# A change to a kernel

A Trainium2 kernel in raw Bass. Each change is traced through the code before it is run; then its result is given, and at the end why.

## The inputs

From the reference program:

~~~python
D_MODEL = 1024
BATCH = 1
SEQ = 1024
DEPTH = 1
CTX_LEN = 256
GRID_W = 64
MIX_WIDTH = D_MODEL
HY_WIDTH = MIX_WIDTH // 2
HG_WIDTH = MIX_WIDTH - HY_WIDTH
HG_HEADS = 4
HG_HEAD_DIM = HG_WIDTH // HG_HEADS
HY_ORDER = 2
HY_SHORT = 3
HY_BANDS = 16
HY_POS_DIM = 2 * HY_BANDS + 1
HY_FILTER_HIDDEN = 64
HY_DECAY_TARGET = 1e-2
HY_FAST_DECAY = 0.3
HY_SLOW_DECAY = 1.5
HY_WINDOW_SHIFT = 0.05
CHUNK = 64
N_EXPERTS = 16
CAPACITY_FACTOR = 2
EXPERT_FF = 2 * D_MODEL
IN_COLS = 3 * HY_WIDTH + 5 * HG_WIDTH
EPS = 1e-6
DEPTH_2 = 2
MIX_W = D_MODEL
FOURIER_W = MIX_W // 4
FOURIER_GROUPS = 4
FOURIER_GD = FOURIER_W // FOURIER_GROUPS
POOL_W = MIX_W // 4
POOL_WINDOWS = (2, 4, 8, 16)
POOL_GD = POOL_W // len(POOL_WINDOWS)
ATTN_W = MIX_W - FOURIER_W - POOL_W
QK_DIM = 64
V_DIM = 2 * QK_DIM
N_HEADS = ATTN_W // V_DIM
QK_W = N_HEADS * 2 * QK_DIM
Q_BLOCK = 128
ROPE_THETA = 10000.0
A_OFF = 0
B_OFF = A_OFF + FOURIER_W
Q_OFF = B_OFF + POOL_W
K_OFF = Q_OFF + QK_W
def setup_inputs(seed=0):
    out = dict(first_inputs(seed))
    for name, value in second_inputs(seed + 1).items():
        if name != "x":
            out[name + "_2"] = value
    return out
def setup_inputs(seed=0):
    import zlib
    import numpy as np
    out = dict(_drawn_inputs(seed))
    spreads = {}
    factors = {'ctx': 8.0,
     'c_ctx': 8.0,
     'hy_conv_b': 5.138,
     'hy_pos_b1': 3.801,
     'hy_freq1': 8.0,
     'hy_pos_b2': 3.218,
     'hy_freq2': 8.0,
     'hy_norm_g': 5.101,
     'hg_lb': 5.534,
     'hg_norm_g': 7.145,
     'norm2_g': 4.88,
     'ctx_2': 2.706,
     'norm_g_2': 4.217,
     'qk_norm_g_2': 8.0,
     'lam_vecs_2': 8.0,
     'subln_g_2': 7.177}
    for name, (base, spread) in spreads.items():
        noise = np.random.default_rng([zlib.crc32(name.encode()), seed]).standard_normal(out[name].shape)
        drawn = base * np.exp(spread * noise) if base else spread * noise
        out[name] = jnp.asarray(drawn.astype(out[name].dtype))
    for name, factor in factors.items():
        out[name] = (out[name] * factor).astype(out[name].dtype)
    return out
~~~

## The kernel

This version passes the check below. Parts that the changes do not touch are left out, as marked.

~~~python
import math
from contextlib import ExitStack, contextmanager
import concourse.bass as bass
import numpy as np
from concourse import mybir
F32 = mybir.dt.float32
F32R = mybir.dt.float32r
BF16 = mybir.dt.bfloat16
U32 = mybir.dt.uint32
ALU = mybir.AluOpType
ACT = mybir.ActivationFunctionType
AX = mybir.AxisListType.X
P = 128
D = 1024
KD = D // P
SEQ = 1024
NT = SEQ // P
CTX = 256
NC_ = CTX // P
TOK = SEQ + CTX
BANK = 512
GRID = 64
EPS = 1e-6
HY = 512
# ... lines 25 to 41 left out
        self.sem, self.n = sem, 0
# ... lines 43 to 48 left out
        self.sem, self.base = sem, 0
    def at(self, k):
        return self.base + 16 * k
    def close(self, k):
        self.base += 16 * k
class Core:
    def __init__(self, nc, io, tap):
        self.nc, self.io, self.tap = nc, io, tap
# ... lines 57 to 61 left out
        self.load = [Lane(self.sem(f"load_done_{i}")) for i in range(12)]
# ... lines 63 to 76 left out
        self.core, self.nc, self.name = core, core.nc, name
# ... lines 78 to 82 left out
    def sb(self, name, shape, dt=F32):
        return self.stack.enter_context(self.nc.sbuf_tensor(f"{self.name}_{name}", shape, dt))
# ... lines 85 to 88 left out
        core = self.core
# ... lines 90 to 93 left out
    def dma_sem(self, name):
        return self.core.sem(f"{self.name}_{name}")
    @contextmanager
    def block(self):
        core = self.core
        mine, core.used_sems = core.used_sems, []
# ... lines 100 to 114 left out
        self.high, self.low = st.sb(name + "_high", shape, F32R), st.sb(name + "_low", shape, F32R)
# ... lines 116 to 122 left out
    at, n = {}, 0
    for name, k in vec:
        at[name] = n
# ... lines 126 to 133 left out
def stage_mods(core, ahead_w, ahead_x):
    nc, io = core.nc, core.io
# ... lines 136 to 138 left out
    with Stage(core, "mods") as st:
# ... lines 140 to 143 left out
        raw = [st.sb(f"raw{i}", [P, KD, BANK]) for i in range(RING)]
# ... lines 145 to 152 left out
        high, low = st.sem("high"), st.sem("low")
        halves = [slice(0, KD // 2), slice(KD // 2, KD)]
# ... lines 155 to 161 left out
        with st.block() as block:
# ... lines 163 to 204 left out
            def _(act):
                act.wait_ge(cols_copied, 1)
                core.act(act, nc.scalar.activation(silu_all[:, :], core.col_a[:, 0:32], ACT.Silu))
                nc.scalar.activation(silu.high[:, :], silu_all[:, :], ACT.Copy).then_inc(silu_done, 1)
                act.wait_ge(cols_copied, 2)
                nc.scalar.activation(lbe[:, :, :], lbd[:, :, :], ACT.Exp).then_inc(mods_done, 1)
                for i in range(len(groups)):
# ... lines 212 to 214 left out
                    for c in halves:
                        nc.scalar.activation(w[i % RP].high[:, c, :], raw[i][:, c, :], ACT.Copy).then_inc(high, 1)
# ... lines 217 to 267 left out
class Vectors:
# ... lines 269 to 271 left out
        self.core, self.nc = core, core.nc
        self.jobs = [("col", g) for g in self.COLS] + [("row", g) for g in self.ROWS] + [("late", i) for i in range(LATE_EARLY)]
        self.N, self.NC, self.NR = len(self.jobs), len(self.COLS), len(self.ROWS)
        self.raw = [st.sb(f"vec{i}", [P, KD // 2, BANK]) for i in range(self.SLOTS)]
# ... lines 276 to 290 left out
        j, half = divmod(h, 2)
# ... lines 292 to 299 left out
    def load_biases(self, sp):
        for to, g in self.bias_of:
            sp.dma_start(to, self.core.io["ada_b"][0][g * BANK:(g + 2) * BANK].partition_broadcast(2)).then_inc(self.biases, 16)
    def add(self, dve, q):
        j, c = divmod(q, self.STEPS)
        kind, _ = self.jobs[j]
# ... lines 306 to 327 left out
        kind, _ = self.jobs[j]
# ... lines 329 to 349 left out
        core, c0 = self.core, 4 * self.COLS[0]
# ... lines 351 to 367 left out
    def copy(self, act, j):
# ... lines 369 to 371 left out
        self.nc.scalar.activation(self.rows[r % 2], self.row_bank[r % 2][0:2, :], ACT.Copy).then_inc(self.copied, 1)
    def store(self, sp, j):
        r = j - self.NC
        kind, g = self.jobs[j]
        if kind == "row":
            sp.wait_ge(self.biased, r + 1)
            to = self.core.mod_rows[0][:, g * BANK:(g + 1) * BANK]
        else:
            sp.wait_ge(self.copied, r - self.NR + 1)
            to = late_rows(self.core, g)
        sp.dma_start(to, self.rows[r % 2]).then_inc(self.kept[r % 2].sem, 16)
# ... lines 383 to 385 left out
    def close(self):
        for r in range(2):
            self.kept[r].close((self.N - self.NC) // 2)
class NextRows:
    STEPS, SLOTS, FINISH = 4, 4, 5
    def __init__(self, core, st, x, whole, spent, staged, banks):
        self.core, self.nc = core, core.nc
        self.N = len(LATE) - LATE_MID
        self.raw = [t.rearrange("p (k n) -> p k n", n=BANK) for t in x]
# ... lines 395 to 397 left out
        self.high, self.low = ([t[:, 4 * v:4 * v + 4, :].rearrange("p h t -> p (h t)") for v in range(2)] for t in staged)
# ... lines 399 to 408 left out
    def split_high(self, act, j):
# ... lines 410 to 412 left out
        for v in range(2):
            self.nc.scalar.activation(self.high[v], self.acc[j % 2][v], ACT.Copy).then_inc(self.highs, 1)
# ... lines 415 to 445 left out
    def finish(self, pe, j):
# ... lines 447 to 450 left out
        to = self.bank[j % 2][0:2, :]
# ... lines 452 to 457 left out
    def copy(self, act, j):
# ... lines 459 to 463 left out
        self.nc.scalar.activation(self.rows[j % 2], self.bank[j % 2][0:2, :], ACT.Copy).then_inc(self.copied, 1)
# ... lines 465 to 473 left out
        self.core, self.nc = core, core.nc
# ... lines 475 to 479 left out
        io = self.core.io
# ... lines 481 to 503 left out
        for part in (TWO_PI_HI, TWO_PI_LO):
# ... lines 505 to 512 left out
class LateMods:
    RING, ROWS, N = 2, 2, LATE_MID
    def __init__(self, core, st, rows):
        self.core, self.nc = core, core.nc
        self.raw = [st.sb(f"raw{i}", [P, KD, BANK]) for i in range(self.RING)]
# ... lines 518 to 535 left out
    def copy(self, act, j):
# ... lines 537 to 539 left out
        self.nc.scalar.activation(self.rows[j % self.ROWS][:, :], self.bank[j % 2][0:2, :], ACT.Copy).then_inc(self.copied, 1)
# ... lines 541 to 547 left out
    def close(self):
        for r in range(self.RING):
            self.lane[r].close(len(range(r, self.N - LATE_EARLY, self.RING)))
        for r in range(self.ROWS):
            self.kept[r].close(len(range(r, self.N - LATE_EARLY, self.ROWS)))
def stage_front(core, name, segs, order, groups, rope=None, space=None, late=None, given=None, follow=False, mod=None,
                ahead=None, filter_inputs=None, vectors=False):
    nc, io = core.nc, core.io
# ... lines 556 to 564 left out
    for i, (g, _) in enumerate(jobs):
# ... lines 566 to 579 left out
    RX, RS, NB, KP = 4, 6, 4, 4
    with Stage(core, name) as st:
# ... lines 582 to 604 left out
        (rms_done, xn_done, turned, out_a, out_v, split, done, copied_a, copied_v, high, low, w_free) = (
            st.sem(k) for k in ("rms", "xn", "turned", "out_a", "out_v", "split", "product", "copied_a", "copied_v",
                                "high", "low", "w_free"))
# ... lines 608 to 657 left out
        with st.block() as block:
# ... lines 659 to 739 left out
            def _(pool):
                def low_of(t):
                    for half, moved in enumerate((out_a, out_v)):
                        pool.wait_ge(moved, t + 1)
                        c = slice(4 * half, 4 * half + 4)
                        hi, lo = (v[:, c, tiles[t][3]] for v in (hT.high, hT.low))
                        nc.gpsimd.tensor_tensor(lo, whole[t % 2][:, c, :], hi.bitcast(F32), ALU.subtract).then_inc(split, 1)
# ... lines 747 to 762 left out
                def part(b):
# ... lines 764 to 806 left out
            def _(act):
# ... lines 808 to 814 left out
                def measure(t):
                    if rescaled_tile(t):
                        act.wait_ge(rescaled, t - FIRST + 1)
                        src, to = x2[t % 2], x[t % RX][:, :]
                    else:
                        x_loaded(act, t)
                        src, to = x[t % RX][:, :], passed
# ... lines 822 to 824 left out
                def modulate(t):
# ... lines 826 to 833 left out
                    nc.scalar.activation(hT.high[:, 0:4, at], whole[t % 2][:, 0:4, :], ACT.Copy).then_inc(out_a, 1)
                def split_high(g, k):
# ... lines 836 to 841 left out
                    nc.scalar.activation(w.high[:, k, :], raw[:, k, :], ACT.Copy).then_inc(high, 1)
                def evacuate(i):
# ... lines 844 to 847 left out
                    nc.scalar.activation(out[o % RS][:, 0:m], bank[i % NB][:, 0:m], ACT.Copy).then_inc(copied_a, 1)
# ... lines 849 to 859 left out
                def place(c):
                    if c >= 2:
                        act.wait_ge(core.hstore[RS + c % 2].sem, core.hstore[RS + c % 2].at(stores_of(c % 2, c)))
                    for v in range(units[c + 1] - units[c]):
# ... lines 864 to 866 left out
                        if v < 2:
                            nc.scalar.activation(staged[c % 2][0][:, 4 * v:4 * v + 4, :], src, ACT.Copy).then_inc(rplaced, 1)
                        else:
                            nc.scalar.activation(staged[c % 2][1][0:QK, 0:HM:2, :], src[0:QK, :, :], ACT.Copy)
                            nc.scalar.activation(staged[c % 2][1][QK:P, 1:HM:2, :], src[QK:P, :, :], ACT.Copy).then_inc(rplaced, 1)
                def key_high(b):
# ... lines 873 to 875 left out
                    nc.scalar.activation(stacked[b % 2].bitcast(F32R), y[b % 2].unsqueeze(2).to_broadcast([P, HM, 2, QK]),
                                         ACT.Copy).then_inc(keyed, 1)
# ... lines 878 to 1140 left out
        self.raw = [rest[:, i * SEQ:(i + 1) * SEQ] for i in range(HY_RAW)]
# ... lines 1142 to 1151 left out
    raw, lane = hyena_raw(core, i)
# ... lines 1153 to 1155 left out
    nc, raw = core.nc, hyena_raw(core, i)[0]
# ... lines 1157 to 1161 left out
def hyena_fold(core, n, tile, natural):
    half = SEQ // 2
    add, sub = core.hyena_start.fold[n % 2]
    lo, hi = tile[:, 1:half], tile[:, SEQ - 1:half:-1] if natural else tile[:, half + 1:SEQ]
# ... lines 1166 to 1169 left out
def stage_filter(core, name="filter"):
    nc, io = core.nc, core.io
    HF = NT // 2
    RS = 6
    with Stage(core, name) as st:
# ... lines 1175 to 1179 left out
        w_high, w_low = (st.sb(k, [P, 2, 2, HY], F32R) for k in ("w_high", "w_low"))
# ... lines 1181 to 1193 left out
        core.hyena_start = start = HyenaStart(core)
# ... lines 1195 to 1197 left out
        with st.block() as block:
# ... lines 1199 to 1266 left out
            def _(act):
                act.wait_ge(core.load[8].sem, core.load[8].at(2))
                nc.scalar.activation(wave_high[HFF:P, :], wave[HFF:P, :], ACT.Copy).then_inc(high, 1)
                nc.scalar.activation(hs[0:HFF, :], wave[0:HFF, :], ACT.Copy).then_inc(high, 1)
                for o in range(2):
                    act.wait_ge(wfold, o + 1)
                    nc.scalar.activation(w_high[:, o, :, :], w_fold[:, o, :, :], ACT.Copy).then_inc(whigh, 1)
# ... lines 1274 to 1281 left out
            def _(pool):
                core.pool(pool, nc.gpsimd.memset(ones[:, :], 1.0))
                nc.gpsimd.memset(w_low[HFF:P, :, :, :].bitcast(F32), 0.0).then_inc(ones_set, 1)
# ... lines 1285 to 1298 left out
            def _(dve):
# ... lines 1300 to 1319 left out
                def size(o, j):
# ... lines 1321 to 1323 left out
                    to = a if j else acc[o][:, :]
# ... lines 1325 to 1337 left out
                def scale(i):
# ... lines 1339 to 1341 left out
                    for odd in range(2):
                        dve.wait_ge(spec, 2 * i + odd + 1)
                        to = eo[odd][i % 2][:, :]
# ... lines 1345 to 1392 left out
        at = [0]
# ... lines 1394 to 1413 left out
def stage_hyena(core, name="hyena"):
    nc, io = core.nc, core.io
# ... lines 1416 to 1419 left out
    with Stage(core, name) as st:
# ... lines 1421 to 1425 left out
        at = [0]
# ... lines 1427 to 1470 left out
        with st.block() as block:
# ... lines 1472 to 1491 left out
            def _(pool):
                core.stored(pool, core.hstore[0:6])
                nc.gpsimd.memset(ones[:, :], 1.0).then_inc(ones_set, 1)
                for o in range(2):
# ... lines 1496 to 1503 left out
                    for f in range(FT):
                        F, Q = o * FT + f, o * (FT - 1) + f
# ... lines 1506 to 1531 left out
            def _(act):
                def head_gates(act):
# ... lines 1534 to 1539 left out
                    nc.scalar.activation(head.q, head.q, ACT.Copy, scale=float(P) ** -0.5).then_inc(hg_q, 1)
# ... lines 1541 to 1559 left out
                def place_u(m):
                    c = m % CH
                    for s in range(2):
                        act.wait_ge(turned, 2 * m + s + 1)
                        nc.scalar.activation(u[s][:, :, c * P:(c + 1) * P],
                                             bank[turning[m // CH] + s][:, :].rearrange("p (j c) -> p j c", c=P),
                                             ACT.Copy).then_inc(u_ready, 1)
# ... lines 1567 to 1573 left out
                def copy_half(n):
# ... lines 1575 to 1578 left out
                    nc.scalar.activation(copied[n % 2], odd[:, :], ACT.Copy).then_inc(half_copied, 1)
# ... lines 1580 to 1598 left out
                def copy_result(n):
# ... lines 1600 to 1604 left out
                    nc.scalar.activation(copied[n % 2], result(n)[1][:, :], ACT.Copy).then_inc(b_copied, 1)
# ... lines 1606 to 1770 left out
            def _(dve):
# ... lines 1772 to 1785 left out
                def part(n):
# ... lines 1787 to 1840 left out
                def finish(n):
# ... lines 1842 to 1844 left out
                    to = x if o else mix[c]
# ... lines 1846 to 1938 left out
def stage_hgrn(core, name="hgrn"):
    nc, io = core.nc, core.io
    H, TL = HG_HEADS, NT + NC_
    ORDER = [[NT + c for c in range(NC_)] + list(range(NT)), [NT + c for c in reversed(range(NC_))] + list(reversed(range(NT)))]
# ... lines 1943 to 1949 left out
    with Stage(core, name) as st:
        v = st.sb("v", [P, TL, BANK])
        mask = st.sb("mask", [P, 4 * NB, P])
        S = [[st.sb(f"s{d}{i}", [P, NT, P]) for d in range(2)] for i in range(2)]
# ... lines 1954 to 1977 left out
        core.out_first = dead[:, 0:BANK].rearrange("p (h c) -> p h c", c=P), dead[:, BANK:2 * BANK]
# ... lines 1979 to 1982 left out
        def halves(tile, side, l, u):
# ... lines 1984 to 1999 left out
        with st.block() as block:
# ... lines 2001 to 2035 left out
            def _(act):
# ... lines 2037 to 2045 left out
                def queries(h):
                    act.wait_ge(core.load[2 + h % 2].sem, core.load[2 + h % 2].at((h + 1) // 2))
                    core.act(act, nc.scalar.activation(q_[h % 2][:, :, :], q_[h % 2][:, :, :], ACT.Silu))
                    nc.scalar.activation(q_[h % 2][:, :, :], q_[h % 2][:, :, :], ACT.Copy, scale=float(P) ** -0.5).then_inc(qscaled, 1)
# ... lines 2050 to 2080 left out
                def kt_copy(h, k):
# ... lines 2082 to 2086 left out
                    nc.scalar.activation(kt[n % 2][:, 0:m, :], bank[turn_bank(n)][:, 0:m * P].rearrange("p (s k) -> p s k", k=P),
                                         ACT.Copy).then_inc(kts, 1)
                def o_copy(h, t):
# ... lines 2090 to 2093 left out
                    nc.scalar.activation(ob[n % 4][:, :], bank[3 + 2 * (n % 2)][:, 0:P], ACT.Copy).then_inc(ocopied, 1)
# ... lines 2095 to 2222 left out
            def _(dve):
# ... lines 2224 to 2261 left out
                def exponents(u, j):
# ... lines 2263 to 2265 left out
                    if side == 0:
                        nc.vector.tensor_tensor(pieces(j, u), middles(side, l, u), halves(KX, side, l, u), ALU.add).then_inc(dd, 1)
                    else:
                        nc.vector.tensor_tensor(pieces(j, u), halves(X, side, l, u), middles(side, l, u), ALU.subtract).then_inc(dd, 1)
# ... lines 2270 to 2274 left out
                def carry_state(h, k):
                    n = h * NSB + k
                    dve.wait_ge(ds, n + 1)
                    for j, s in enumerate(batch(k)):
                        d, i = divmod(s, STEPS)
                        new = bank[6 + n % 2][:, j * P:(j + 1) * P]
                        to = s0[:, :] if i == 0 else S[h % 2][d][:, ORDER[d][i + 1], :]
# ... lines 2282 to 2384 left out
def stage_mix_norm(core, raw, yo, hT, logits, name="mixout"):
    nc, io = core.nc, core.io
    H = HG_HEADS
    WP = 4
    RY, RX = 3, 4
    with Stage(core, name) as st:
# ... lines 2391 to 2397 left out
        y = [Parts(st, f"y{i}", [P, KD, P]) for i in range(RY)]
        w = Parts(st, "w", [P, KD, D])
        gate = st.sb("gate", [P, D])
        w_raw = [raw[0][:, i * 2 * D:(i + 1) * 2 * D].rearrange("p (k n) -> p k n", n=BANK) for i in range(2)]
# ... lines 2402 to 2407 left out
        hyena, gain, rooted, silu, gated, turned, placed, done, added, w_high, w_low, y_high, y_low = (
            st.sem(k) for k in ("hyena", "gain", "rooted", "silu", "gated", "turned", "placed", "product", "added",
                                "w_high", "w_low", "y_high", "y_low"))
        xrooted, xnormed, xturned, out_a, out_v = (st.sem(k) for k in ("x_rooted", "x_normed", "x_turned", "out_a", "out_v"))
        sc, sh = core.sc[2], core.mod1[:, 24:32, 0]
        with st.block() as block:
            @block.sync
            def _(sp):
# ... lines 2416 to 2427 left out
                def load_w(p):
                    half, part = divmod(p, 2)
                    if p >= 2:
                        sp.wait_ge(w_low, p - 1)
                    sp.dma_start(w_raw[p % 2], io["w_out"][0][part * BANK:(part + 1) * BANK, half * BANK:(half + 1) * BANK].rearrange(
# ... lines 2433 to 2453 left out
            def w_piece(p):
                half, part = divmod(p, 2)
                k, c = slice(4 * part, 4 * part + 4), slice(half * BANK, (half + 1) * BANK)
                return w_raw[p % 2], w.high[:, k, c], w.low[:, k, c]
            @block.scalar
            def _(act):
# ... lines 2460 to 2471 left out
                def place(t):
                    act.wait_ge(turned, t + 1)
                    nc.scalar.activation(yT[:, 4:8, t * P:(t + 1) * P],
                                         bank[0][:, :].rearrange("p (k t) -> p k t", t=P), ACT.Copy,
# ... lines 2476 to 2478 left out
                    if t >= RY:
                        act.wait_ge(done, 2 * (t - RY + 1))
                    nc.scalar.activation(y[t % RY].high[:, :, :], yT[:, :, t * P:(t + 1) * P], ACT.Copy).then_inc(y_high, 1)
# ... lines 2482 to 2493 left out
                for p in range(WP):
                    act.wait_ge(core.load[8 + p % 2].sem, core.load[8 + p % 2].at(p // 2 + 1))
                    raw_, hi, _ = w_piece(p)
                    nc.scalar.activation(hi, raw_, ACT.Copy).then_inc(w_high, 1)
# ... lines 2498 to 2511 left out
            def _(pe):
# ... lines 2513 to 2540 left out
                for t in range(NT):
                    if 1 <= t < NT - 1:
                        turn(t + 1)
                    pe.wait_ge(y_low, t + 1)
                    for half in range(2):
# ... lines 2546 to 2548 left out
                        for k in range(KD):
                            if n < 2 and k % 4 == 0:
                                pe.wait_ge(w_low, 2 * n + k // 4 + 1)
                            part = k // 4
                            last = product(nc, bank[1 + 2 * (n % 2) + part][:, :], y[t % RY][:, k, :],
# ... lines 2554 to 2566 left out
            def _(dve):
# ... lines 2568 to 2578 left out
                def results(t):
# ... lines 2580 to 2582 left out
                    for half in range(2):
                        n = 2 * t + half
                        c = slice(half * BANK, (half + 1) * BANK)
# ... lines 2586 to 2605 left out
                for p in range(WP):
                    dve.wait_ge(w_high, p + 1)
                    raw_, hi, lo = w_piece(p)
                    nc.vector.tensor_tensor(lo, raw_, hi.bitcast(F32), ALU.subtract).then_inc(w_low, 1)
# ... lines 2610 to 2622 left out
            def _(pool):
                def low(t):
                    pool.wait_ge(y_high, t + 1)
                    nc.gpsimd.tensor_tensor(y[t % RY].low[:, :, :], yT[:, :, t * P:(t + 1) * P],
                                            y[t % RY].high[:, :, :].bitcast(F32), ALU.subtract).then_inc(y_low, 1)
# ... lines 2628 to 2639 left out
        for j in range(2):
            core.load[j].close(NT // 2)
            core.load[2 + j].close(NT // 2)
            core.load[8 + j].close(WP // 2)
# ... lines 2644 to 2649 left out
def load_piece(core, sp, raw, n):
    e, i = divmod(n, UNITS)
    if i < 2 * FG:
        side, r = divmod(i, 4)
        which, part = divmod(r, 2)
        w = core.io["exp_w3" if which else "exp_w1"][0][e]
        src = w[part * BANK:(part + 1) * BANK, side * D:(side + 1) * D]
# ... lines 2657 to 2661 left out
def stage_router(core, scores, raw, late, first, name="router"):
    nc, io = core.nc, core.io
    ROUNDS, HT, RH, TURN = CAP // 8, NT // 2, 4, 12
    with Stage(core, name) as st:
# ... lines 2666 to 2687 left out
        with st.block() as block:
# ... lines 2689 to 2722 left out
            def _(pe):
# ... lines 2724 to 2754 left out
                for e in range(E):
                    pe.wait_ge(onehot, e + 1)
                    to = small[:, 0:6] if e == 0 else picks[:, 6 * e:6 * e + 6]
                    for t in range(NT):
                        last = nc.tensor.matmul(to, hot[e % RH][:, :, t], tv[:, t, e, :], start=(t == 0), stop=(t == NT - 1))
# ... lines 2760 to 2770 left out
            def _(act):
# ... lines 2772 to 2776 left out
                for s in range(2):
                    x, hi, _ = first.half(raw, s)
                    nc.scalar.activation(hi, x, ACT.Copy).then_inc(first.high, 1)
                for half in range(2):
# ... lines 2781 to 2786 left out
                    c = slice(4 * half, 4 * half + 4)
                    nc.scalar.activation(first.xgT.high[:, c, :], first.xw[:, c, :], ACT.Copy).then_inc(xhigh, 1)
            @block.vector
            def _(dve):
# ... lines 2791 to 2824 left out
                x, hi, lo = first.half(raw, 0)
                nc.vector.tensor_tensor(lo, x, hi.bitcast(F32), ALU.subtract).then_inc(first.low, 1)
# ... lines 2827 to 2849 left out
                for half in range(2):
                    dve.wait_ge(xhigh, half + 1)
                    c = slice(4 * half, 4 * half + 4)
# ... lines 2853 to 2855 left out
def stage_moe(core, raw, yo, first, late, follow, name="moe"):
    nc, io = core.nc, core.io
    RW, RP = len(raw), 3
    with Stage(core, name) as st:
# ... lines 2860 to 2864 left out
        high, low, xplaced = first.high, first.low, first.xplaced
# ... lines 2866 to 2870 left out
        core.last_scatter = last_scatter
# ... lines 2872 to 2877 left out
        with st.block() as block:
# ... lines 2879 to 2889 left out
            def _(pool):
# ... lines 2891 to 2896 left out
                def split_x(e):
                    for half in range(2):
                        pool.wait_ge(xwhole, 2 * e + half + 1)
                        c = slice(4 * half, 4 * half + 4)
# ... lines 2901 to 2919 left out
            def _(pe):
# ... lines 2921 to 2930 left out
                def up_piece(e, i):
                    side, r = divmod(i, 4)
                    which, part = divmod(r, 2)
                    n, u = e * 2 + side, e * UNITS + i
                    if part == 0 and n:
# ... lines 2936 to 2939 left out
                    for kk in range(4):
                        if kk % 2 == 0:
                            pe.wait_ge(low, 2 * u + kk // 2 + 1)
                        k = 4 * part + kk
# ... lines 2944 to 2986 left out
            def half_piece(u, s):
                c = slice(s * KD * BANK // 2, (s + 1) * KD * BANK // 2)
                return raw[u % RW][:, c], w[u % RP].high[:, c], w[u % RP].low[:, c]
            @block.scalar
            def _(act):
                def split_high(u):
# ... lines 2993 to 2997 left out
                    for s in range(2):
                        x, hi, _ = half_piece(u, s)
                        nc.scalar.activation(hi, x, ACT.Copy).then_inc(high, 1)
# ... lines 3001 to 3009 left out
                def place_h(n):
                    act.wait_ge(hturn, n + 1)
                    f = n % FG
                    nc.scalar.activation(hidT.high[:, 4 * f:4 * f + 4, :],
                                         bank[4 + n % 2][:, :].rearrange("p (k t) -> p k t", t=P),
                                         ACT.Copy).then_inc(hhigh, 1)
# ... lines 3016 to 3034 left out
            def _(dve):
                def split_low(u):
                    if u >= E * UNITS:
                        return
                    for s in range(0 if u else 1, 2):
                        dve.wait_ge(high, 2 * u + s + 1)
                        x, hi, lo = half_piece(u, s)
                        nc.vector.tensor_tensor(lo, x, hi.bitcast(F32), ALU.subtract).then_inc(low, 1)
# ... lines 3043 to 3048 left out
                def result(e):
# ... lines 3050 to 3052 left out
                    for half in range(2):
                        c = slice(half * BANK, (half + 1) * BANK)
# ... lines 3055 to 3086 left out
def stage_attend(core, l, tiles_q, y_att, ahead, name):
    nc, io = core.nc, core.io
# ... lines 3089 to 3091 left out
    LAG, PAIR = 3, 2
# ... lines 3093 to 3105 left out
    with Stage(core, name) as st:
# ... lines 3107 to 3120 left out
        with st.block() as block:
# ... lines 3122 to 3144 left out
            def _(pe):
                def score(i, m):
                    h, t, k0, k1 = items[i]
                    hb, tok = h % 2, slice(t * P, (t + 1) * P)
# ... lines 3149 to 3153 left out
                    for c in range(0, blocks(i) * P, BANK):
                        n = min(BANK, blocks(i) * P - c)
                        key = slice(k0 * P + c, k0 * P + c + n)
# ... lines 3157 to 3172 left out
                def values(i, s):
# ... lines 3174 to 3176 left out
                    g, part = r // PAIR, 2 * (r % PAIR) + s
                    h, i0 = groups[g]
                    k0, n = items[i0][2], blocks(i0)
                    if part == 0:
# ... lines 3181 to 3184 left out
                    for b in range(n * part // 4, n * (part + 1) // 4):
                        last = nc.tensor.matmul(value_bank[:, 0:PAIR * P], v[h % 2][:, k0 + b, :], pT[g % 2][:, b, :],
                                                start=(b == 0), stop=(b == n - 1))
                    if part == 3:
# ... lines 3189 to 3200 left out
            def _(act):
# ... lines 3202 to 3208 left out
                def place(i, s):
# ... lines 3210 to 3217 left out
                    nc.scalar.activation(pT[g % 2][:, b0:b0 + n, col:col + P],
                                         turn_bank[:, 0:n * P].rearrange("p (b t) -> p b t", t=P), ACT.Copy).then_inc(placed, 1)
# ... lines 3220 to 3271 left out
                        nc.vector.reciprocal(rinv[:, i - 1, :], sums[:, i - 1, :]).then_inc(inverted, 1)
                    if i == 1:
                        lam_difference()
                    if 2 <= i <= N + 1:
                        mix(i - 2)
                    if i < N:
                        bound(i, 1)
                    if i == 0:
                        lam_products()
        for j in range(2):
# ... lines 3282 to 3291 stand in the diff
    W = TL * P
    PADL, PADR = 16, 8
    RQ = 4
    with Stage(core, name) as st:
        eo = [st.sb(f"eo{i}", [P, 2, BANK]) for i in range(2)]
        tabc = [st.sb(f"tabc{i}", [P, NC_, CTX]) for i in range(2)]
        F = [[st.sb(f"f{cs}{c}", [P, W]) for c in range(2)] for cs in range(2)]
        dft = [st.sb("dcos", [P, P]), st.sb("dsin", [P, P])]
        wf, wp = st.sb("wf", [P, 2, P]), st.sb("wp", [P, 2, P])
        M = [st.sb("m_cos", [P, 2, P]), st.sb("m_sin", [P, 2, P])]
# ... lines 3302 to 3330 left out
        with st.block() as block:
            @block.sync
            def _(sp):
# ... lines 3334 to 3339 left out
                for g in range(4):
                    r = slice((g % 2) * 64, (g % 2) * 64 + 64)
# ... lines 3342 to 3355 left out
                for p in range(len(raw)):
                    load_out_weights(core, sp, l, raw, p)
# ... lines 3358 to 3443 left out
            def _(act):
# ... lines 3445 to 3455 left out
                for i, (cs, c, t0, nt) in enumerate(fjobs):
                    act.wait_ge(fdone, i + 1)
                    u_ = 2 * cs + c
                    if t0 < NT:
                        if u_ >= 2:
                            act.wait_ge(combined, u_ - 1)
                        to, n = eo[u_ % 2][:, 0 if t0 == 0 else 1, :], BANK
                    else:
                        to, n = F[cs][c][:, SEQ:W], CTX
                    nc.scalar.activation(to, bank[1 + i % 3][:, 0:n], ACT.Copy).then_inc(fcopied, 1)
# ... lines 3466 to 3468 left out
                    if i == 3:
# ... lines 3470 to 3474 left out
                        core.act(act, nc.scalar.activation(M[0][:, :, :], mm[:, 0, :, :], ACT.Copy))
                        nc.scalar.activation(M[1][:, :, :], mm[:, 1, :, :], ACT.Copy, scale=-1.0).then_inc(mcopied, 1)
# ... lines 3477 to 3482 left out
            def _(dve):
# ... lines 3484 to 3498 left out
                for i, (j, t0, nt) in enumerate(seg_u):
# ... lines 3500 to 3513 left out
                    if j == 0:
                        step(take(slice(0, 64), s1, 0))
                        double(s2, s1, 2)
                        take(slice(64, 128), s2, 1).then_inc(pool_done, 1)
                    else:
                        double(s2, s1, 2)
                        double(s1, s2, 4)
                        step(take(slice(0, 64), s1, 3))
                        double(s2, s1, 8)
                        take(slice(64, 128), s2, 7).then_inc(pool_done, 1)
# ... lines 3524 to 3544 left out
        core.load[7].close(1)
        core.load[8].close(1)
def stage_out2(core, l, halves, raw, space, rows, following, name):
    nc, io = core.nc, core.io
    n_tiles = len(rows)
    WP = 4
    RY = 3
    with Stage(core, name) as st:
        w = Parts(st, "w", [P, KD, D])
        y = [Parts(st, f"y{i}", [P, KD, P]) for i in range(RY)]
# ... lines 3555 to 3569 stand in the diff
                sp.dma_start(gate_bias[:, :], io["b_mod_2"][l, 2 * D:3 * D].partition_broadcast(P)).then_inc(gates, 16)
                for t, (src, _, _) in enumerate(rows):
                    if t >= 3:
# ... lines 3573 to 3618 stand in the diff
                for n in range(2 * n_tiles):
                    t, half = divmod(n, 2)
                    c = slice(half * BANK, (half + 1) * BANK)
                    dve.wait_ge(done, n + 1)
                    dve.wait_ge(core.load[t % 3].sem, core.load[t % 3].at(t // 3 + 1))
                    if t >= 3:
                        dve.wait_ge(core.store[t % 3].sem, core.store[t % 3].at(t // 3))
                    nc.vector.tensor_tensor(out[t % 3][:, c], bank[n % 8][:, :], gate[rows[t][2]][:, c],
                                            ALU.mult).then_inc(scaled, 1)
                    dve.wait_ge(scaled, n + 1)
                    nc.vector.tensor_tensor(out[t % 3][:, c], out[t % 3][:, c], x[t % 3][:, c], ALU.add).then_inc(added, 1)
            @block.gpsimd
            def _(pool):
                def low(t):
                    for j in range(2):
                        pool.wait_ge(y_high, 2 * t + j + 1)
                        c = slice(4 * j, 4 * j + 4)
                        nc.gpsimd.tensor_tensor(y[t % RY].low[:, c, :], halves[j][:, :, t * P:(t + 1) * P],
                                                y[t % RY].high[:, c, :].bitcast(F32), ALU.subtract).then_inc(y_low, 1)
                low(0)
                for t, (_, dst, _) in enumerate(rows):
                    if t + 1 < n_tiles:
                        low(t + 1)
                    pool.wait_ge(added, 2 * t + 2)
                    pool.dma_start(dst, out[t % 3][:, :]).then_inc(core.store[t % 3].sem, 16)
# ... lines 3644 to 3650 stand in the diff
def build_program(nc, io, out, tap=None, upto=99):
    core = Core(nc, io, tap)
    with core.stack:
        core.ident = core.keep("ident", [P, P])
        core.col_a, core.col_b = core.keep("col_a", [P, N_A]), core.keep("col_b", [P, N_B])
        core.col_c = core.keep("col_c", [HFF, 4])
        core.lb = core.keep("lb", [P, 2, 8])
        core.mod1 = core.keep("mod1", [P, 48, 2])
        core.mod2 = [core.keep(f"mod2_{l}", [P, 24, 2]) for l in range(2)]
        core.sc = [core.keep(f"sc{i}", [P, 8]) for i in range(7)]
        core.eps, core.silu = core.keep("eps", [P, 1]), core.keep("silu", [P, 32])
        core.hy_rms, core.hy_rstd = core.keep("hy_rms", [P, NT]), core.keep("hy_rstd", [P, NT])
        core.moe_idx, core.moe_gate = core.keep("moe_idx", [P, E], U32), core.keep("moe_gate", [P, E])
        core.mod_rows = [core.dram("mod_rows1", [2, 48 * P]), core.dram("mod_rows2", [2, 24 * P]),
                         core.dram("mod_rows3", [2, 24 * P])]
# ... lines 3666 to 3669 left out
    io = core.io
    core.hy_wave = core.dram("hy_wave", [HFF, SEQ])
    with Stage(core, "first") as st:
        raw, x = st.sb("raw", [P, KD, BANK]), [st.sb(f"x{i}", [P, D]) for i in range(4)]
# ... lines 3674 to 3680 left out
def run_first_projection(core, given):
    io = core.io
    win, (wave, w0, w1, skips) = given
    core.filter_in = win, wave, [w[:, :].rearrange("p (s c) -> p s c", s=2) for w in (w0, w1)], [
        skips[:, o * HY:(o + 1) * HY] for o in range(2)]
    def filter_inputs(sp):
        for r in range(2):
            rows = slice(r * HFF, (r + 1) * HFF)
# ... lines 3689 to 3695 left out
    core.proj_t = core.dram("proj_t", [24 * P, TOK])
    core.vg = core.dram("vg", [TOK, 2 * BANK])
# ... lines 3698 to 3714 left out
    core.spectra = core.dram("spectra", [2, 2, SEQ, HY])
    stage_filter(core)
def run_hyena(core, out):
    core.mix_t = core.dram("mix_t", [D, SEQ])
    stage_hyena(core)
def run_hgrn(core, out):
    core.hg_o = core.dram("hg_o", [SEQ, HG_HEADS * P])
    stage_hgrn(core)
class FirstExpert:
# ... lines 3724 to 3730 left out
        self.gathered, self.xturn, self.xwhole, self.xplaced, self.high, self.low = (
            core.sem("moe_" + k) for k in ("gathered", "x_turned", "x_whole", "x_placed", "high", "low"))
    def half(self, raw, s):
        c = slice(s * KD * BANK // 2, (s + 1) * KD * BANK // 2)
        return raw[0][:, c], self.w.high[:, c], self.w.low[:, c]
def run_moe(core, out):
    core.x1 = core.dram("x1", [SEQ, D])
    core.xn2 = core.dram("xn2", [SEQ, D])
    core.scattered = core.sem("moe_scattered")
    core.shared = Stage(core, "shared")
    with Stage(core, "first_head") as sf:
        core.head_parts = [sf.sb(k, [P, 2, TOK], F32R) for k in ("q", "k_high", "k_low")]
        core.head_v = sf.sb("v", [P, NT + NC_, P])
    core.z = core.shared.sb("z", [P, ZN])
    with Stage(core, "moe_w") as sw:
        raw = [core.z[:, ZN - KD * BANK:ZN], core.z[:, 0:KD * BANK], sw.sb("raw2", [P, KD * BANK])]
# ... lines 3747 to 3774 left out
        self.raw = raw[0][:, :].rearrange("p (k n) -> p k n", n=BANK)
# ... lines 3776 to 3781 left out
def load_front_weights(core, sp, raw, w, p):
    c = slice(2 * p, 2 * p + 2)
    sp.dma_start(raw[:, c, :], w[2 * p * P:(2 * p + 2) * P, :].rearrange("(k p) n -> p k n", p=P)
                 ).then_inc(core.load[4 + p].sem, 16)
def load_mod_rows(core, sp, l, to):
    row, bias = to
# ... lines 3788 to 3791 left out
def run_second_front(core, l, space=None, given=None, ahead=None, mod=None):
    io = core.io
    nctx = NC_ if l == 0 else 0
    if l == 0:
        core.x2 = core.dram("x2", [SEQ, D])
        core.x3, core.ctx3 = core.dram("x3", [SEQ, D]), core.dram("ctx3", [CTX, D])
        core.a_tok, core.b_t = core.dram("a_tok", [TOK, 256]), core.dram("b_t", [256, TOK])
        core.v_tok = core.dram("v_tok", [TOK, BANK])
        core.q_parts, core.k_high, core.k_low = (core.dram(k, [2 * HEADS2, P, TOK]) for k in ("q_parts", "k_high", "k_low"))
        core.gate_t = core.dram("gate_t", [D, TOK])
# ... lines 3802 to 3823 left out
    io = core.io
# ... lines 3825 to 3828 left out
        run_second_front(core, l, given=(front_raw, [core.z[:, i * D:(i + 1) * D] for i in range(4)]), ahead=tile, mod=mod)
# ... lines 3830 to 3845 left out
        raw = [front_raw[:, 4 * i:4 * i + 4, :] for i in range(2)]
# ... lines 3847 to 3866 left out
def tables():
# ... lines 3868 to 3881 left out
    lo, hi = math.log(1e-2) / 1.5, math.log(1e-2) / 0.3
    deltas = np.abs(np.linspace(lo, hi, HY, dtype=f32))
# ... lines 3884 to 3890 left out
    half = SEQ // 2
# ... lines 3892 to 3903 left out
    half = QK // 2
# ... lines 3905 to 3931 left out
    io = {k: nc.dram_tensor("in_" + k, a.shape, mybir.dt.from_np(a.dtype), kind="ExternalInput").ap()
          for k, a in arrays.items()}
# ... lines 3934 to 3937 left out
~~~

## The check

Each version is built for the chip and then run in the instruction-level simulator with its race detector on. The run must end, and the outputs must be finite and agree with the reference within bounds. A version can fail by a data race, a semaphore race, a deadlock, NaN or inf, wrong values, a read of memory that it has not written, or a refusal by the build. The simulator fills memory that was never written with NaN and refuses most reads of bytes that still belong to an earlier tile. The race detector takes semaphore waits and drains, with what follows from them, as order. Queue order serves between TensorE's matmuls and transposes, except in the row-tile case below; on another engine it does not order a compute instruction's write after an earlier compute instruction's read, whatever the distance. It also counts as data races, when nothing orders them, two engines on one PSUM bank and 32-partition quadrant, reads included; two matmuls from different row tiles of one tiling mode into one bank and quadrant; and two Pool instructions in which different Q7 cores both read or both write the same 16 partitions, the cores being counted from each operand's start partition. A wait on an engine's compute instruction covers its earlier compute instructions. Most reads of SBUF or PSUM bytes last written under another tensor's name are refused, padding included.

## Change 1, to the kernel above

~~~diff
--- before.py
+++ after.py
@@ -3282,10 +3282,10 @@
             core.load[j].close(HEADS2 // 2)
         for j in range(4):
             core.load[2 + j].close(3 * HEADS2 // 2)
-def load_out_weights(core, sp, l, raw, p):
+def load_out_weights(core, sp, l, raw, p, to=None):
     half, part = divmod(p, 2)
-    sp.dma_start(raw[p % 2][:, :, :], core.io["w_out_2"][l][part * BANK:(part + 1) * BANK, half * BANK:(half + 1) * BANK].rearrange(
-        "(k p) n -> p k n", p=P)).then_inc(core.load[3 + p % 2].sem, 16)
+    sp.dma_start(raw[p], core.io["w_out_2"][l][part * BANK:(part + 1) * BANK, half * BANK:(half + 1) * BANK].rearrange(
+        "(k p) n -> p k n", p=P)).then_inc(to or core.load[3 + p % 2].sem, 16)
 def stage_mix2(core, l, segs, a, tab, y_att, y_mix, raw, name):
     nc, io = core.nc, core.io
     TL = sum(n for _, n in segs)
@@ -3555,15 +3555,18 @@
         parts = [space[:, i * D:(i + 1) * D] for i in range(8)]
         gate, x, out = parts[0:2], parts[2:5], parts[5:8]
         gate_bias = st.sb("gate_bias", [P, D])
+        third = st.sb("w_third", [P, 4, BANK])
+        third_loaded = st.dma_sem("w_third_loaded")
+        w_raw = [raw[0][:, :, :], raw[1][:, :, :], third[:, :, :], raw[0][:, :, :]]
         bank = st.banks(8)
         gates, done, scaled, added, w_high, w_low, y_high, y_low = (st.sem(k) for k in (
             "gates", "product", "scaled", "added", "w_high", "w_low", "y_high", "y_low"))
         with st.block() as block:
             @block.sync
             def _(sp):
-                for p in range(2, WP):
-                    sp.wait_ge(w_low, p - 1)
-                    load_out_weights(core, sp, l, raw, p)
+                load_out_weights(core, sp, l, w_raw, 2, third_loaded)
+                sp.wait_ge(w_low, 3)
+                load_out_weights(core, sp, l, w_raw, 3)
                 for v in range(2):
                     sp.dma_start(gate[v][:, :], core.mod_rows[1 + l][v, 2 * D:3 * D].partition_broadcast(P)
                                  ).then_inc(gates, 16)
@@ -3573,46 +3576,57 @@
                         sp.wait_ge(added, 2 * (t - 2))
                     sp.dma_start(x[t % 3][:, :], src).then_inc(core.load[t % 3].sem, 16)
                     if t == 3:
-                        sp.wait_ge(w_low, WP)
+                        sp.wait_ge(w_low, 2 * WP)
                     following(sp, t)
-            def w_piece(p):
+            def w_piece(p, s):
                 half, part = divmod(p, 2)
-                k, c = slice(4 * part, 4 * part + 4), slice(half * BANK, (half + 1) * BANK)
-                return raw[p % 2][:, :, :], w.high[:, k, c], w.low[:, k, c]
+                k, c = slice(4 * part + 2 * s, 4 * part + 2 * s + 2), slice(half * BANK, (half + 1) * BANK)
+                return w_raw[p][:, 2 * s:2 * s + 2, :], w.high[:, k, c], w.low[:, k, c]
             @block.scalar
             def _(act):
                 def high(t):
                     if t >= RY:
                         act.wait_ge(done, 2 * (t - RY + 1))
                     for j in range(2):
-                        nc.scalar.activation(y[t % RY].high[:, 4 * j:4 * j + 4, :], halves[j][:, :, t * P:(t + 1) * P],
-                                             ACT.Copy).then_inc(y_high, 1)
-                high(0)
+                        high_half(t, j)
+                def high_half(t, j):
+                    nc.scalar.activation(y[t % RY].high[:, 4 * j:4 * j + 4, :], halves[j][:, :, t * P:(t + 1) * P],
+                                         ACT.Copy).then_inc(y_high, 1)
                 for p in range(WP):
-                    act.wait_ge(core.load[3 + p % 2].sem, core.load[3 + p % 2].at(p // 2 + 1))
-                    raw_, hi, _ = w_piece(p)
-                    nc.scalar.activation(hi, raw_, ACT.Copy).then_inc(w_high, 1)
-                for t in range(1, n_tiles):
+                    for s in range(2):
+                        if p == 0:
+                            high_half(0, s)
+                        if s == 0 and p == 2:
+                            act.wait_ge(third_loaded, 16)
+                        elif s == 0:
+                            act.wait_ge(core.load[3 + p % 2].sem, core.load[3 + p % 2].at(p // 2 + 1))
+                        raw_, hi, _ = w_piece(p, s)
+                        nc.scalar.activation(hi, raw_, ACT.Copy).then_inc(w_high, 1)
+                    if p == 1:
+                        high(1)
+                for t in range(2, n_tiles):
                     high(t)
             @block.tensor
             def _(pe):
                 for n in range(2 * n_tiles):
                     t, half = divmod(n, 2)
-                    pe.wait_ge(y_low, 2 * t + 2)
                     if n >= 8:
                         pe.wait_ge(scaled, n - 7)
                     for k in range(KD):
-                        if n < 2 and k % 4 == 0:
-                            pe.wait_ge(w_low, 2 * n + k // 4 + 1)
+                        if k % 4 == 0:
+                            pe.wait_ge(y_low, 2 * t + k // 4 + 1)
+                        if n < 2 and k % 2 == 0:
+                            pe.wait_ge(w_low, 4 * n + k // 2 + 1)
                         last = product(nc, bank[n % 8][:, :], y[t % RY][:, k, :], w[:, k, half * BANK:(half + 1) * BANK],
                                        k == 0, k == KD - 1)
                     last.then_inc(done, 1)
             @block.vector
             def _(dve):
                 for p in range(WP):
-                    dve.wait_ge(w_high, p + 1)
-                    raw_, hi, lo = w_piece(p)
-                    nc.vector.tensor_tensor(lo, raw_, hi.bitcast(F32), ALU.subtract).then_inc(w_low, 1)
+                    for s in range(2):
+                        dve.wait_ge(w_high, 2 * p + s + 1)
+                        raw_, hi, lo = w_piece(p, s)
+                        nc.vector.tensor_tensor(lo, raw_, hi.bitcast(F32), ALU.subtract).then_inc(w_low, 1)
                 dve.wait_ge(gates, 48)
                 for v in range(2):
                     core.dve(dve, nc.vector.tensor_tensor(gate[v], gate[v], gate_bias[:, :], ALU.add))
@@ -3644,7 +3658,7 @@
                 for j in range(3):
                     pool.wait_ge(core.store[j].sem, core.store[j].at(len(range(j, n_tiles, 3))))
         for j in range(2):
-            core.load[3 + j].close(WP // 2)
+            core.load[3 + j].close(1 + j)
         for j in range(3):
             core.load[j].close(len(range(j, n_tiles, 3)))
             core.store[j].close(len(range(j, n_tiles, 3)))
~~~

### Trace

**Step 1. Hunks in order.**
- `load_out_weights`: new `to=None`. The destination changes from `raw[p % 2][:, :, :]` to `raw[p]`, and the semaphore becomes `to or core.load[3 + p % 2].sem`.
- `stage_out2` setup: adds SBUF tile `third` [P, 4, 512], semaphore `third_loaded`, and list `w_raw` of four entries (entries 0 and 3 are `raw[0]`).
- sync: p=2 goes to `third` at once; p=3 goes to `raw[0]` after `w_low` 3; the wait at t == 3 becomes `2 * WP`.
- `w_piece(p, s)`: half pieces of two k planes.
- scalar: interleaves y halves of tile 0 with w halves; tile 1 follows p=1.
- tensor: finer waits on `y_low` and `w_low`.
- vector: eight half subtractions.
- end: `core.load[3 + j].close(1 + j)`.

**Step 2. Is `raw[p]` a legal operand in every caller?** `stage_mix2` runs `for p in range(len(raw)): load_out_weights(core, sp, l, raw, p)`. The printed list is `raw = [front_raw[:, 4 * i:4 * i + 4, :] for i in range(2)]`, two sliced access patterns, so p is 0 and 1 and no whole tensor handle is passed. The call from that list into mix2 is left out. In `stage_out2` all four entries are sliced to [P, 4, 512]. The source view `(k p) n -> p k n` of 512 rows by 512 columns is [128, 4, 512], so shapes agree. Indices 2 and 3 exist in `w_raw`.

**Step 3. Which semaphore gets which load?** p=0 in mix2 adds 16 to `load[3]`, and p=1 adds 16 to `load[4]`. p=2 passes `third_loaded`. p=3 has `to=None` and adds 16 to `load[4]`, since 3 % 2 = 1. ACT waits: p=0 `load[3].at(1)`; p=1 `load[4].at(1)`; p=2 `third_loaded` 16; p=3 `load[4].at(3 // 2 + 1)` = `at(2)`. Each target equals the total issued. The closes are 1 for `load[3]` and 2 for `load[4]`, matching 1 and 2 loads. A semaphore object passed through `or` is an ordinary handle; nothing printed makes it false.

**Step 4. Can p=3's increments help meet the wait for p=1?** Both use `load[4]`, and the Trainium skill's DMA page warns that two DMAs in flight on one semaphore can satisfy a wait with mixed increments. SP issues p=3 after `sp.wait_ge(w_low, 3)`. DVE's increments are p0s0→1, p0s1→2, p1s0→3. The third follows `dve.wait_ge(w_high, 3)`, and ACT's third w activation comes after its `load[4].at(1)` wait. So p=1 has landed and been observed before p=3 is issued. The value 2 would have left that open; 3 does not.

**Step 5. Does p=3 overwrite `raw[0]` while it is read?** Readers are ACT at w_high 1 and 2, and DVE at w_low 1 and 2. `w_low` reaching 3 covers DVE's earlier instructions, and its `w_high` 3 wait covers ACT's. `raw[1]` is still being read by p1s1, but SP does not write it here. The next possible writer is `following`, whose body is left out; at t=3 it sits behind `w_low` 8, the last of eight DVE increments. Leaving that at 4 would have been short. The old code reached t=0 with two full pieces done, the new one with one and a half; the transfers printed between go to gate, x and gate_bias, none of which are weight bytes.

**Step 6. `following` and `load[4]`.** `load_front_weights` increments `load[4 + p]`. For p=0 this is `load[4]`, while ACT may wait for `at(2)`. The t=3 wait of `w_low` 8 needs `w_high` 8, after ACT's p=3 wait, so the order stands. The base arithmetic for `load[4]` stays at two loads.

**Step 7. The immediate write of `third`.** SP's first instruction now writes new SBUF without a wait. What earlier user of those bytes could still be active? The block's entry and exit lines are left out. The scratch `w` of this same stage was already written by ACT after only the `load[3]` wait, a load issued in the preceding stage; fresh scratch already depended on the block boundary. That argues for, without proving, an ordered boundary; an outstanding store out of mix2's scratch would be an exception, and the printed part shows that stage's results going to `y_mix` in SBUF. The load covers all 4 × 512 words of each partition before ACT's wait on 16, so no unwritten byte is read.

**Step 8. Space.** `third` adds 8 KiB per partition. Here `w` is 64 KiB, `y` 24 KiB and `gate_bias` 4 KiB, making 100 KiB with the addition. The persistent size `ZN` and the enclosing tiles are not printed, so no total can be formed against roughly 208 KiB. Residual risk remains.

**Step 9. Half pieces.** p=2, s=1: half=1, part=0, k=2:4, c=512:1024, source `third[:, 2:4, :]`. p=3, s=0: k=4:6 from `raw[0][:, 0:2, :]`. Over p and s the eight rectangles cover [8, 1024] once. Operands are [P, 2, 512] on all sides.

**Step 10. ACT order and y counts.** The sequence is y0j0, w1, y0j1, w2, w3, w4, y1j0, y1j1, w5 to w8, then tiles 2 onward. `y_high` stays in tile order, as Pool's `2 * t + j + 1` expects. Tile 1 needs no `done` wait; tile 3 calls `high(3)`, waiting `done` 2. Is there a cycle? PE n=0 needs w_low 4 and y_low 2, and n=1 needs w_low 8; ACT reaches w8 without any `done` wait, and SP needs only w_low 3 for p=3. No cycle. `high_half` is defined before its first call.

**Step 11. PE waits.** n=0: k=0,2,4,6 wait w_low 1,2,3,4, which are the planes p0s0, p0s1, p1s0, p1s1. n=1: 5,6,7,8. From n=2 everything is covered. For y, k=0 waits `2t+1` (planes 0 to 3) and k=4 waits `2t+2`; at t=7 those are 15 and 16. `done` follows k=7, so it implies both Pool halves ended. Hence ACT's rewrite of `y[t % 3].high` after `done` is ordered after Pool's read of it, and Pool's `low` rewrite comes through `y_high`, past ACT's `done` wait. Waits inside an open accumulation group do not disturb it; bank `n % 8` belongs to one group until `scaled` n-7.

**Step 12. DVE.** Eight waits `2p+s+1` match ACT's eight increments; gates then wait 48 for three loads, unchanged.

**Step 13. Weighing.** No counted mismatch was found. The riskiest new access is the p=3 load into `raw[0]` on the shared `load[4]`, closed by `sp.wait_ge(w_low, 3)`. Next comes the early write of `third` and its 8 KiB, resting on unprinted lines. The expectation is that the version will pass.

Verdict before the run: it passes the check (chance of passing: 86 in 100).

### Result

The version passed the check. It also gave the right result on a Trainium2 chip.

## Why change 1 passed

A near version failed with a semaphore race:

~~~text
SemaphoreRace: SP (I-25868) increments semaphore 107:load_done_4 from 496 to 512 and is not ordered after Activation (I-25909)'s wait for it >= 496, which can be met by SP (I-25350) (incremented it to 496) and also by this update: on hardware the wait may pass after either.
~~~

From that version to this one:

~~~diff
--- before.py
+++ after.py
@@ -3566,5 +3566,5 @@
             def _(sp):
                 load_out_weights(core, sp, l, w_raw, 2, third_loaded)
-                sp.wait_ge(w_low, 2)
+                sp.wait_ge(w_low, 3)
                 load_out_weights(core, sp, l, w_raw, 3)
                 for v in range(2):
~~~

The riskiest line pair is `sp.wait_ge(w_low, 3)` and the p=3 load behind it. `load_out_weights` without `to` puts p=3 on `core.load[3 + p % 2]`, which is `load[4]`, the semaphore that p=1 already used. ACT waits on `load[4]` at `at(1)` for p=1 and at `at(2)` for p=3.

A wait on `w_low` 3 covers DVE's third subtraction, which followed `w_high` 3. ACT signals that only after its `at(1)` wait has passed. The p=3 increment therefore comes after that wait.

With `w_low` 2 only p=0's two halves are covered; ACT may still be waiting for p=1. The message fits exactly: SP takes `load_done_4` from 496 to 512 and is not ordered after Activation's wait for 496. The ids are likely p=3's load, ACT's p=1 wait and, for I-25350, p=1's load. The old data hazard on `raw[0]` is already closed by 2, so the third count protects ACT's wait on the semaphore, and through it the read of p=1's piece in `raw[1]`.

The deciding rule is in the message: a later increment must be ordered after a wait it could also meet, or after the increments which that wait counted; with `w_low` 2 it is ordered after neither. The DMA page gives the hardware reason, since two DMAs in flight on one semaphore can satisfy a wait early. In the kernel before the change, p=3 waited for `w_low` 2, counted in whole pieces, so p=1 had been split.

The trace in hindsight. The forecast was right. Step 4 decided it: it derived that 3 orders p=3 after ACT's `load[4]` wait and that 2 would not, which the near version's run confirms. Step 7 overstates one thing: it says the printed part shows mix2's results going to `y_mix` in SBUF, but of `y_mix` only the parameter name is printed there. Step 2 left mix2's call open, step 7 rested on unprinted block entry lines, and step 8 could not total the space. The simulator run settles the build, the fit and the order of the early `third` load for the checker; the chip run shows a right result, not the absence of every race. Step 5 argued only t=3 for `following`; the calls at t below 3 stayed unseen, and the pass answers them for the checker.

To carry over. When pieces are split finer and one load moves to its own semaphore, recount each wait before a DMA that reuses a semaphore: it must cover the earlier wait on that semaphore, or the increments which that wait counted, not only the readers of the buffer.
